# A change to a kernel

A Trainium2 kernel in raw Bass. Each change is traced through the code before it is run; then its result is given, and at the end why.

## The inputs

From the reference program:

~~~python
D_MODEL = 1024
BATCH = 1
SEQ = 4096
DEPTH = 1
N_META = 16
N_Q_HEADS = 8
N_KV_HEADS = 2
HEAD_DIM = 64
Q_GROUP = N_Q_HEADS // N_KV_HEADS
ATTN_DIM = N_Q_HEADS * HEAD_DIM
KV_DIM = N_KV_HEADS * HEAD_DIM
WINDOW = 128
BLK = 128
PAD = BLK - N_META
N_BUCKETS = 32
MAX_DISTANCE = 128
CONV_CH = D_MODEL // 2
CONV_W = 3
IN_PROJ = ATTN_DIM + 2 * KV_DIM + 3 * CONV_CH
MIX_DIM = ATTN_DIM + CONV_CH
SPLITS = (ATTN_DIM, ATTN_DIM + KV_DIM, ATTN_DIM + 2 * KV_DIM,
          ATTN_DIM + 2 * KV_DIM + CONV_CH, ATTN_DIM + 2 * KV_DIM + 2 * CONV_CH)
N_GROUPS = 4
EXPERTS_PER_GROUP = 8
N_EXPERTS = N_GROUPS * EXPERTS_PER_GROUP
TOP_K = 2
D_EXPERT = D_MODEL // 2
MOE_BLK = 128
EPS = 1e-6
NEG_INF = -1e30
kernel_name = 'hymba_swa_sink_shortconv_hier_moe'
_drawn_inputs = setup_inputs
def setup_inputs(seed: int = 0) -> dict:
    key = jax.random.key(seed)
    ks = jax.random.split(key, 20)
    f32 = jnp.float32
    def nrm(k, shape, scale):
        return jax.random.normal(k, shape, f32) * scale
    def gain(k, shape):
        return 1.0 + 0.02 * jax.random.normal(k, shape, f32)
    return {
        'x': nrm(ks[0], (BATCH, SEQ, D_MODEL), 1.0),
        'meta_tokens': nrm(ks[1], (N_META, D_MODEL), 1.0),
        'rel_bias': nrm(ks[2], (N_BUCKETS, N_Q_HEADS), 0.2),
        'mix_norm_g': gain(ks[3], (DEPTH, D_MODEL)),
        'w_in': nrm(ks[4], (DEPTH, D_MODEL, IN_PROJ), D_MODEL ** -0.5),
        'q_norm_g': gain(ks[5], (DEPTH, HEAD_DIM)),
        'k_norm_g': gain(ks[6], (DEPTH, HEAD_DIM)),
        'attn_sinks': nrm(ks[7], (DEPTH, N_Q_HEADS), 0.5),
        'conv_w': nrm(ks[8], (DEPTH, CONV_W, CONV_CH), CONV_W ** -0.5),
        'attn_out_norm_g': gain(ks[9], (DEPTH, ATTN_DIM)),
        'conv_out_norm_g': gain(ks[10], (DEPTH, CONV_CH)),
        'w_out': nrm(ks[11], (DEPTH, MIX_DIM, D_MODEL), MIX_DIM ** -0.5),
        'ffn_norm_g': gain(ks[12], (DEPTH, D_MODEL)),
        'w_group_router': nrm(ks[13], (DEPTH, D_MODEL, N_GROUPS), D_MODEL ** -0.5),
        'b_group_router': nrm(ks[14], (DEPTH, N_GROUPS), 0.01),
        'w_expert_router': nrm(ks[15], (DEPTH, D_MODEL, N_GROUPS, EXPERTS_PER_GROUP), D_MODEL ** -0.5),
        'b_expert_router': nrm(ks[16], (DEPTH, N_GROUPS, EXPERTS_PER_GROUP), 0.01),
        'w_gate': nrm(ks[17], (DEPTH, N_EXPERTS, D_MODEL, D_EXPERT), D_MODEL ** -0.5),
        'w_up': nrm(ks[18], (DEPTH, N_EXPERTS, D_MODEL, D_EXPERT), D_MODEL ** -0.5),
        'w_down': nrm(ks[19], (DEPTH, N_EXPERTS, D_EXPERT, D_MODEL), D_EXPERT ** -0.5),
    }
def setup_inputs(seed=0):
    import zlib
    import numpy as np
    out = dict(_drawn_inputs(seed))
    spreads = {}
    factors = {'q_norm_g': 2.948,
     'k_norm_g': 2.941,
     'attn_sinks': 64.0,
     'attn_out_norm_g': 11.251,
     'conv_out_norm_g': 10.965,
     'b_group_router': 25.205,
     'b_expert_router': 21.337,
     'ffn_norm_g': 6.099}
    for name, (base, spread) in spreads.items():
        noise = np.random.default_rng([zlib.crc32(name.encode()), seed]).standard_normal(out[name].shape)
        drawn = base * np.exp(spread * noise) if base else spread * noise
        out[name] = __import__('jax').numpy.asarray(drawn.astype(out[name].dtype))
    for name, factor in factors.items():
        out[name] = (out[name] * factor).astype(out[name].dtype)
    return out
~~~

## The kernel

This version passes the check below. Parts that the changes do not touch are left out, as marked.

~~~python
import math
from contextlib import ExitStack
import numpy as np
import concourse.bass as bass
from concourse import mybir
ALU = mybir.AluOpType
ACT = mybir.ActivationFunctionType
F32 = mybir.dt.float32
F32R = mybir.dt.float32r
F16 = mybir.dt.float16
BF16 = mybir.dt.bfloat16
I32 = mybir.dt.int32
AX = mybir.AxisListType.X
RMAX = bass.bass_isa.ReduceOp.max
P = 128
D = 1024
KD = D // P
# ... lines 18 to 20 left out
HEADS, KV, HD = 8, 2, 64
AD = HEADS * HD
CC = 512
IN = 2304
O_K, O_B, O_C, O_H = 512, 768, 1280, 1792
# ... lines 26 to 32 left out
XS = 256.0
PS = 2.0 ** 14
BW = 384
C_ID, C_TRI, C_ONE, C_W32, C_SLOT, C_W4, C_TOK, C_JUNK, C_EPS = 0, 128, 256, 384, 416, 448, 452, 453, 454
CW = 456
# ... lines 38 to 71 left out
    def __init__(self, sem, per=1, first=1):
        self.sem, self.per, self.first = sem, per, first
# ... lines 74 to 78 left out
def after(eng, signal, t, part=None):
    value = signal.at(t, part)
    if not isinstance(value, int) or value > 0:
        eng.wait_ge(signal.sem, value)
def hold(eng, passed):
    eng.sem_inc(passed, 1)
def build(nc, x, meta_tokens, rel_bias, mix_norm_g, w_in, q_norm_g, k_norm_g, attn_sinks, conv_w,
          attn_out_norm_g, conv_out_norm_g, w_out, ffn_norm_g, w_group_router, b_group_router,
          w_expert_router, b_expert_router, w_gate, w_up, w_down, consts, onehot, out):
    x2 = x.rearrange("b s d -> (b s) d")
    table = nc.dram_tensor("slot_table", [E * CAP, 2], I32).ap()
    hn_dram = nc.dram_tensor("hn_rows", [SEQ + P, D], F32).ap()
# ... lines 91 to 94 left out
    with ExitStack() as keep:
        def ksb(name, shape, dt):
            return keep.enter_context(nc.sbuf_tensor(name, shape, dt))
        cst = ksb("cst", [P, CW], F32)
        ident = cst[:, C_ID:C_ID + P]
        blocks_of = ksb("blocks_of", [P, 3 * E], I32)
        held = keep.enter_context(nc.semaphore("held"))
# ... lines 102 to 105 left out
        raw_in = {n: [keep.enter_context(nc.semaphore(f"raw_in_{n}_{p}")) for p in range(1 if n == "down" else 2)] for n in raw}
# ... lines 107 to 110 left out
        psA, psB, psC, psD, psE, psF, psG, psH = (
            keep.enter_context(nc.psum_tensor(f"ps{c}", [P, 512], F32)) for c in "ABCDEFGH")
        slots, slots_old = ksb("slots", [P, 4, 2], I32), ksb("slots_old", [P, 3, 2], I32)
        rows_of_y = ksb("rows_of_y", [P, 1], I32)
        rt_stat = ksb("rt_stat", [P, 9], F32)
# ... lines 116 to 141 left out
def mixer(nc, ctx, env):
# ... lines 143 to 145 left out
     cst, ident, blocks_of, held, wi_all, load_expert, raw, keep, rt_stat) = (env[n] for n in (
         "x2 meta_tokens rel_bias mix_norm_g w_in q_norm_g k_norm_g attn_sinks conv_w attn_out_norm_g "
         "conv_out_norm_g w_out ffn_norm_g w_group_router b_group_router w_expert_router b_expert_router "
         "consts onehot out table hn_dram u_dram band_dram bcast cst ident blocks_of held wi_all load_expert raw keep rt_stat").split())
    psA, psB, psC, psD, psE, psF, psG, psH = (env[f"ps{c}"] for c in "ABCDEFGH")
    def sb(name, shape, dt=F32):
        return ctx.enter_context(nc.sbuf_tensor(name, shape, dt))
    def sig(name, per=1, first=1):
        return Signal(keep.enter_context(nc.semaphore(name)), per, first)
# ... lines 155 to 163 left out
    g_mix, g_out = sb("g_mix", [P, KD]), sb("g_out", [P, KD])
    g_k = sb("g_k", [P, HD])
    scale_w = sb("scale_w", [P, 8])
    inv_in, inv_out = scale_w[:, 4:5], scale_w[:, 5:6]
    s_stat = sb("s_stat", [P, 8])
    s_scale, inv_s = s_stat[:, 4:5], s_stat[:, 5:6]
    xt, xres = sb("xt", [P, D]), sb("xres", [P, D])
    x16 = sb("x16", [P, 2, D], F16)
    both_xT = sb("both_xT", [P, 2, KD, P], F16)
    stat = sb("stat", [P, 64])
    qsq, ksq = sb("qsq", [P, AD]), sb("ksq", [P, KV * HD])
    qn, q16 = qsq, sb("q16", [P, HEADS, 2, HD], F16)
    kn, k16 = sb("kn", [P, KV, HD]), sb("k16", [P, 2, KV, 2, HD], F16)
    qT, kT = sb("qT", [P, HEADS, P], F16), sb("kT", [P, 2, KV, 2 * P], F16)
    vst, V = sb("vst", [P, KV, 2, HD], F16), sb("V", [P, 2, KV, 2, HD], F16)
    Cs, Bs, u = sb("Cs", [P, CC]), sb("Bs", [P, CC]), sb("u", [P, CC])
# ... lines 180 to 186 left out
    both_mT = sb("both_mT", [P, 2, KD, P], F16)
    h = sb("h", [P, D])
    both_hnT = w_out_split.spare(KD * P).bitcast(F16).rearrange("p (a k c) -> p a k c", a=2, k=KD)
    hn_halves = a[:].bitcast(F16), Cs[:].bitcast(F16)
    a_halves = m16[:, 0, 0:CC], m16[:, 1, 0:CC]
    q_rows = q16[:].rearrange("p h a d -> p (h a d)")
    def places(t):
        late = isinstance(t, int) and t >= TILES - 2
        own = isinstance(t, int) and t == TILES
# ... lines 196 to 201 stand in the diff
    both16 = sb("both16", [P, E], F16)
    running = sb("running", [P, E])
# ... lines 204 to 210 left out
    ss_x, r_x, ss_a, r_a, ss_c, r_c, ss_h, r_h = (stat[:, n:n + 1] for n in range(8))
    ln1 = [stat[:, 8 + n:9 + n] for n in range(4)]
    ss_q, ln_q, r_q = stat[:, 12:20], stat[:, 20:28], stat[:, 28:36]
    ss_k, ln_k, r_k = stat[:, 36:38], stat[:, 38:40], stat[:, 40:42]
    rx_x, rx_a, rx_c = (stat[:, 42 + n:43 + n] for n in range(3))
# ... lines 216 to 219 left out
    v_max, v_root, v_scale, inv_v = (v_stat[:, n:n + 1] for n in range(4))
    hn_scale, inv_rt, inv_hn = rt_stat[:, 4:5], rt_stat[:, 7:8], rt_stat[:, 8:9]
    w_sq = h[:].rearrange("p (k c) -> p k c", k=KD)
    O_V = O_K + KV * HD
    x_in, x_rs, x_hi_s, x_lo_s = sig("x_in", 16, 0), sig("x_rs", 4, 0), sig("x_hi_s", 1, 0), sig("x_lo_s", 1, 0)
    blank, xT_in = sig("blank", 1, 0), sig("xT_in", 32, 0)
    pq, pkv, pc, ph, pb = sig("pq"), sig("pkv", 1, 0), sig("pc", 1, 0), sig("ph", 1, 0), sig("pb")
    q_sq, q_ss, q_rs, q_n = sig("q_sq"), sig("q_ss"), sig("q_rs", 2), sig("q_n")
    q_hi, q_lo, qT_in = sig("q_hi"), sig("q_lo"), sig("qT_in", 16)
    k_sq, k_ss, k_rs, k_n = sig("k_sq", 1, 0), sig("k_ss", 1, 0), sig("k_rs", 2, 0), sig("k_n", 2, 0)
    k_hi, k_lo, kT_in, k_prev = sig("k_hi", 1, 0), sig("k_lo", 1, 0), sig("kT_in", 16, 0), sig("k_prev")
    v_sq, v_cols, v_bound, v_rooted, v_scaled = (sig(n).sem for n in "v_sq v_cols v_bound v_rooted v_scaled".split())
    v_hi, v_st, v_prev, v_cur = sig("v_hi", 1, 0), sig("v_st", 1, 0), sig("v_prev"), sig("v_cur", 1, 0)
    c_sb, u_s, u_out, um_in, b_sb = (
# ... lines 234 to 241 left out
    xres_in, h_ps, h_s, h_rs, hn_s = (
        sig("xres_in", 16), sig("h_ps", 2), sig("h_s", 2), sig("h_rs", 3), sig("hn_s"))
    rows_out, hn_out = sig("rows_out", 16), sig("hn_out", 16)
    hn_hi_s, hn_lo_s, hnT_in = sig("hn_hi_s"), sig("hn_lo_s"), sig("hnT_in", 32)
    lg_ps, cnt_ps = sig("lg_ps"), sig("cnt_ps")
    R1, R2 = 19, 10
# ... lines 248 to 255 stand in the diff
    l1_done, bound, all_bound, scaled, hi_done, lo_done = (
        {n: sig(f"{what}_{n}").sem for n in ("in", "out")} for what in
        ("l1_done", "bound", "all_bound", "scaled", "hi_done", "lo_done"))
    splits = {"in": w_in_split, "out": w_out_split}
    g_of = {"in": g_mix, "out": g_out}
    which_of = {"in": 0, "out": 1}
    FIRST_CHUNKS, LAST_CHUNKS = range(KD // 2), range(KD // 2, KD)
# ... lines 263 to 269 stand in the diff
    banks = (psA, psB, psC, psD, psE, psF, psG, psH)
    last = sig("last").sem
# ... lines 272 to 278 stand in the diff
    def live(t, lo, hi=TILES):
        return not isinstance(t, int) or lo <= t <= hi
    def sync(sp):
        def load_weights_in():
            for k in range(KD):
                sp.dma_start(w_in_split.raw(k), w_in[0, k * P:(k + 1) * P, :]).then_inc(w_chunk[k], 16)
# ... lines 285 to 302 stand in the diff
                sp.dma_start(w_rt[:, k, GROUPS:], w_expert_router[0, k * P:(k + 1) * P].rearrange(
                    "p g e -> p (g e)")).then_inc(small_in, 16)
        def seen(signal, t, part=None):
            after(sp, signal, t, part)
            hold(sp, held)
        def turn(signal, t, places, source, ready):
            seen(*ready)
            sp.dma_start_transpose(places, source).then_inc(signal.sem, 16)
        sp.dma_start(cst[:], consts).then_inc(cst_in, 16)
# ... lines 312 to 321 stand in the diff
                sp.dma_start(xt[P - N_META:P, :], meta_tokens).then_inc(x_in.sem, 16)
            else:
                seen(x_hi_s, t - 1)
                seen(x_lo_s, t - 1)
                sp.dma_start(xt[:], x2[bass.ds((t - 1) * P, P), :]).then_inc(x_in.sem, 16)
# ... lines 327 to 352 left out
        def turn_q(t):
            seen(s_ps, t - 1)
            seen(q_hi, t)
            turn(qT_in, t, qT[:], q_rows, (q_lo, t))
        def turn_k(t):
            seen(k_prev, t)
            seen(k_hi, t)
            turn(kT_in, t, kT[:].rearrange("p a v c -> p (a v) c")[:, :, P:],
                 k16[:].rearrange("p a v b d -> p (a v b d)"), (k_lo, t))
        def store_u(t):
            seen(u_s, t)
            sp.dma_start(u_dram[bass.ds(t * P, P), :], u[:]).then_inc(u_out.sem, 16)
# ... lines 365 to 367 left out
        def load_shifted(t):
            seen(u_out, t)
            seen(cv, t - 1, 5)
            for back in (1, 2):
                sp.dma_start(um[:, back - 1, :], u_dram[bass.ds(t * P - back, P), :]).then_inc(um_in.sem, 16)
        def body(t):
# ... lines 374 to 388 stand in the diff
                load_residual(t - 1)
            if attn:
# ... lines 391 to 400 left out
            if proj:
                turn_k(t + 1)
                store_u(t + 1)
            if attn:
# ... lines 405 to 410 stand in the diff
        load_residual(t - 2)
        turn_prob(t - 1)
        turn_c(t - 1)
        turn_q(t)
# ... lines 415 to 435 left out
    def tensor(pe):
        def split_mm(ps, left, name, n, fresh=False, chunks=range(KD), opens=0, closes=KD - 1):
            weights, width = splits[name], ps.shape[1]
            for k in chunks:
                if fresh:
                    part = 2 * k + 1 + int(n >= weights.cut)
                    pe.wait_ge(hi_done[name], part)
                    pe.wait_ge(lo_done[name], part)
                for j, (l, r) in enumerate(((0, 0), (0, 1), (1, 0))):
# ... lines 445 to 456 stand in the diff
            nc.tensor.matmul(banks[head][:, 0:BW], rbx[head // 4][0:BUCKETS + 1, head % 4 * P:(head % 4 + 1) * P], hot,
                             start=True, stop=True).then_inc(band_ps, 1)
        pe.wait_ge(cst_in, 16)
        def scores(t):
            after(pe, qT_in, t)
# ... lines 462 to 467 stand in the diff
                    after(pe, c_sb, t)
                if j == 3:
                    after(pe, u_s, t)
# ... lines 471 to 496 left out
        def project_q(t):
            after(pe, xT_in, t)
            after(pe, b_sb, t - 1)
            split_mm(psG[:, :], both_xT, "in", 0).then_inc(pq.sem, 1)
        def project_kv(t, routed):
            after(pe, xT_in, t)
            after(pe, k_n, t - 1)
# ... lines 504 to 520 stand in the diff
            after(pe, v_cur, t)
            after(pe, s_sb, t)
            for hd in range(HEADS):
                if hd % 4 == 0:
                    after(pe, probT_in[hd // 4], t)
                kv, ps, at = hd // 4, (psA, psB)[hd // 4], hd % 4 * P
                for c, half in ((0, 0), (0, 1), (1, 1), (1, 0)):
                    m = nc.tensor.matmul(ps[:, at:at + (P, HD)[half]], both_probT[:, half, hd, c, :],
                                         V[:, c, kv, 0:2 - half, :].rearrange("p a d -> p (a d)"),
                                         start=(c == 0 and half == 0), stop=(c == 1 and half == 0))
# ... lines 531 to 537 stand in the diff
            if live(newest, 0):
# ... lines 539 to 548 left out
        def project_b(t):
            after(pe, q_sq, t)
            after(pe, q_n, t)
            split_mm(psG[:, :], both_xT, "in", O_B).then_inc(pb.sem, 1)
        def body(t):
            proj, attn, res, count = live(t + 1, 0), live(t, 1), live(t - 1, 1), live(t - 2, 1)
            full = proj and live(t + 1, 1)
            if attn:
                scores(t)
            if count:
                counts_of(t - 2, t)
# ... lines 560 to 573 stand in the diff
                values(t)
            if full:
                project_h(t + 1)
            if res:
# ... lines 578 to 583 stand in the diff
        counts_of(t - 3, t - 1)
        out_half(t - 2, cT_in, LAST_CHUNKS)
# ... lines 586 to 604 left out
    def scalar(act):
        s = nc.scalar
        def rstd(signal, t, ss, ln, r, width, at=0):
            s.activation(ln, ss, ACT.Ln, bias=eps, scale=1.0 / width).then_inc(signal.sem, 1)
            after(act, signal, t, at + 1)
            s.activation(r, ln, ACT.Exp, scale=-0.5).then_inc(signal.sem, 1)
        def halve(signal, t, source, junk, ss, ln, r, rx, width, upper, done):
            s.activation(junk, source, ACT.Square, accum_out=ss).then_inc(signal.sem, 1)
            after(act, signal, t, 1)
            rstd(signal, t, ss, ln, r, width, 1)
            after(act, signal, t, 3)
# ... lines 616 to 624 stand in the diff
                    act.wait_ge(w_out_in, 16 * KD)
                if k:
                    act.wait_ge(l1_done[n], k)
                s.activation(unread, splits[n].raw(k), ACT.Abs,
                             accum_out=l1[:, which_of[n], k:k + 1]).then_inc(l1_done[n], 1)
        def split_hi(n, chunks):
            w = splits[n]
            act.wait_ge(scaled[n], 1)
            for k in chunks:
                for part in range(2):
# ... lines 635 to 637 left out
                    s.activation(w.half(0, k, lo, hi - lo), w.raw(k, lo, hi), ACT.Copy,
                                 scale=g_of[n][:, k:k + 1]).then_inc(hi_done[n], 1)
# ... lines 640 to 646 left out
        def weigh(t):
            for hd in range(HEADS):
# ... lines 649 to 652 left out
                if hd % 4 == 3:
# ... lines 654 to 656 left out
                    s.activation(prob16[:, 0, g * D:(g + 1) * D], prob_flat[:, g * D:(g + 1) * D], ACT.Copy,
                                 scale=PS).then_inc(p_hi.sem, 1)
            after(act, sink_ds, t)
            s.activation(sink_e, sink_d, ACT.Exp).then_inc(sink_es.sem, 1)
        def norm_c(t):
# ... lines 662 to 665 left out
            after(act, c_lo, t - 1)
# ... lines 667 to 675 stand in the diff
            after(act, a_lo, t)
            after(act, hnT_in, t - 1)
            if isinstance(t, int) and t == TILES - 2:
                after(act, xT_in, TILES)
            s.activation(upper.bitcast(BF16), h[:], ACT.Square, accum_out=ss_h).then_inc(h_rs.sem, 1)
# ... lines 681 to 683 left out
        def upper_hn(t):
            (upper, _), _, rows = places(t)
            after(act, hn_s, t)
            s.activation(upper, rows[:], ACT.Copy, scale=hn_scale).then_inc(hn_hi_s.sem, 1)
        def norm_q(t):
            after(act, pq, t)
            after(act, q_lo, t - 1)
            s.activation(qsq[:], psG[:, :], ACT.Square, scale=inv_in).then_inc(q_sq.sem, 1)
            after(act, q_ss, t)
            after(act, q_n, t - 1)
            rstd(q_rs, t, ss_q, ln_q, r_q, HD)
# ... lines 695 to 701 stand in the diff
                act.wait_ge(v_rooted, 1)
# ... lines 703 to 709 stand in the diff
            rstd(k_rs, t, ss_k, ln_k, r_k, HD)
        def upper_q(t):
            after(act, q_n, t)
            after(act, qT_in, t - 1)
            s.activation(q16[:, :, 0, :], qn[:].rearrange("p (h d) -> p h d", h=HEADS), ACT.Copy,
                         scale=XS).then_inc(q_hi.sem, 1)
        def upper_k(t):
            after(act, k_n, t)
            after(act, kT_in, t - 1)
            s.activation(k16[:, 0], kn[:].unsqueeze(2).to_broadcast([P, KV, 2, HD]), ACT.Copy).then_inc(k_hi.sem, 1)
        def drain_c(t, turned):
# ... lines 721 to 727 stand in the diff
            upper = places(t)[1][0]
# ... lines 729 to 739 left out
        def drain_b(t):
            after(act, pb, t)
            after(act, cv, t - 1)
            s.activation(Bs[:], psG[:, :], ACT.Copy, scale=inv_in).then_inc(b_sb.sem, 1)
# ... lines 744 to 753 stand in the diff
                split_hi("out", LAST_CHUNKS)
            if attn:
                norm_c(t)
            norm_x(t + 2)
            if res:
# ... lines 759 to 762 left out
            if proj:
                norm_kv(t + 1)
            if full:
                upper_q(t + 1)
# ... lines 767 to 773 stand in the diff
            if res:
# ... lines 775 to 782 stand in the diff
        norm_c(t - 1)
        norm_q(t)
        norm_kv(t)
        upper_q(t)
# ... lines 787 to 789 left out
        drain_c(t, t - 3)
# ... lines 791 to 802 left out
    def gpsimd(pool):
# ... lines 804 to 811 left out
        def all_partitions(n):
            pool.wait_ge(bound[n], 2 if n == "out" else 1)
            w = which_of[n]
            pool.partition_all_reduce(scale_w[:, 2 + w:3 + w], scale_w[:, w:w + 1], P, RMAX).then_inc(all_bound[n], 1)
        all_partitions("in")
        for part in range(2):
            pool.dma_start(table[part * E * CAP // 2:(part + 1) * E * CAP // 2].rearrange("(p r) w -> p (r w)", p=P),
                           fill.rearrange("p r j w -> p (r j w)")).then_inc(filled, 16)
        for c in range(2):
            pool.dma_start(hn_dram[SEQ:SEQ + P, c * CC:(c + 1) * CC], yc[:]).then_inc(zeroed, 16)
            pool.dma_start(out[SEQ:SEQ + P, c * CC:(c + 1) * CC], yc[:]).then_inc(zeroed, 16)
        pool.wait_ge(band_sb, HEADS)
        for place, head, n in band_places:
            pool.dma_start(band_dram[:, head * BW:(head + n) * BW], place[:, 0:n * BW]).then_inc(band_out, 16)
# ... lines 826 to 833 stand in the diff
            proj, attn, count = live(t + 1, 0), live(t, 1), live(t - 2, 1)
            if isinstance(t, int) and t == 1:
                pool.wait_ge(small_in, 16 * 21)
            if attn:
# ... lines 838 to 860 left out
            if proj:
                if live(t + 1, 1):
                    after(pool, o_ps, t)
                    after(pool, v_cur, t)
                    hold(pool, held)
                    g.tensor_copy(V[:, 0, :], V[:, 1, :]).then_inc(v_prev.sem, 1)
                    after(pool, v_prev, t + 1)
# ... lines 868 to 875 stand in the diff
        after(pool, listed, TILES)
    def vector(dve):
        v = nc.vector
        steps = [0]
        def set_up(ins):
            steps[0] += 1
            ins.then_inc(dve_step, 1)
            dve.wait_ge(dve_step, steps[0])
# ... lines 884 to 900 left out
        def scale_of_scores():
# ... lines 902 to 912 left out
            set_up(v.tensor_scalar(inv_s.bitcast(I32), bits[:, 1:2], float(-(16 << 23)), None, ALU.add))
# ... lines 914 to 920 stand in the diff
            v.tensor_scalar(sI[:, 4:5], v_root.bitcast(I32), 0x7F800000, None, ALU.bitwise_and).then_inc(v_scaled, 1)
# ... lines 922 to 924 left out
            v.tensor_scalar(v_scale.bitcast(I32), sI[:, 5:6], -1.0, float(239 << 23), ALU.mult, ALU.add).then_inc(v_scaled, 1)
            v.tensor_scalar(inv_v.bitcast(I32), sI[:, 5:6], float(1 << 23), None, ALU.add).then_inc(v_scaled, 1)
            dve.wait_ge(v_scaled, 4)
            v.tensor_scalar(inv_v, inv_v, inv_in, None, ALU.mult).then_inc(v_scaled, 1)
            dve.wait_ge(v_scaled, 5)
        def scales_of_router():
# ... lines 931 to 953 left out
        def scale_of(n):
# ... lines 955 to 967 left out
        def split_lo(n, chunks):
            w = splits[n]
            for k in chunks:
                for part in range(2):
                    lo, hi = w.cols(part)
                    dve.wait_ge(hi_done[n], 2 * k + part + 1)
                    v.scalar_tensor_tensor(w.half(1, k, lo, hi - lo), w.raw(k, lo, hi), g_of[n][:, k:k + 1],
                                           w.half(0, k, lo, hi - lo), ALU.mult, ALU.subtract).then_inc(lo_done[n], 1)
# ... lines 976 to 1037 left out
        def add_residual(t):
            rows = places(t)[2]
# ... lines 1040 to 1044 left out
            for n, ps in enumerate((psE, psF)):
                after(dve, h_ps, t, n + 1)
                c = slice(n * 512, (n + 1) * 512)
                v.scalar_tensor_tensor(h[:, c], ps[:, :], inv_out, rows[:, c], ALU.mult, ALU.add).then_inc(h_s.sem, 1)
        def lower_c(t):
            after(dve, c_hi, t)
# ... lines 1051 to 1057 stand in the diff
            v.tensor_copy(kT[:, :, :, 0:P], kT[:, :, :, P:]).then_inc(k_prev.sem, 1)
        def scale_hn(t):
            rows = places(t)[2]
            after(dve, h_s, t)
            after(dve, h_rs, t)
            v.scalar_tensor_tensor(rows[:], h[:], r_h, g_ffn[:], ALU.mult, ALU.mult).then_inc(hn_s.sem, 1)
        def lower_hn(t):
            (upper, lower), _, rows = places(t)
            after(dve, hn_hi_s, t)
            v.scalar_tensor_tensor(lower, rows[:], hn_scale, upper, ALU.mult, ALU.subtract).then_inc(hn_lo_s.sem, 1)
        def sum_q(t):
            after(dve, q_sq, t)
            after(dve, q_rs, t - 1)
            v.tensor_reduce(ss_q, qsq[:].rearrange("p (h d) -> p h d", h=HEADS), AX, ALU.add).then_inc(q_ss.sem, 1)
        def sum_k(t):
            after(dve, k_sq, t)
            after(dve, k_rs, t - 1)
# ... lines 1075 to 1081 stand in the diff
            v.scalar_tensor_tensor(qn[:].rearrange("p (h d) -> p h d", h=HEADS),
                                   psG[:, :].rearrange("p (h d) -> p h d", h=HEADS), inv_in,
                                   r_q.unsqueeze(2).to_broadcast([P, HEADS, HD]),
                                   ALU.mult, ALU.mult).then_inc(q_n.sem, 1)
# ... lines 1086 to 1092 stand in the diff
        def lower_q(t):
            after(dve, q_hi, t)
            v.scalar_tensor_tensor(q16[:, :, 1, :], qn[:].rearrange("p (h d) -> p h d", h=HEADS), XS,
                                   q16[:, :, 0, :], ALU.mult, ALU.subtract).then_inc(q_lo.sem, 1)
        def lower_k(t):
            after(dve, k_hi, t)
            v.tensor_tensor(k16[:, 1], kn[:].unsqueeze(2).to_broadcast([P, KV, 2, HD]), k16[:, 0],
                            ALU.subtract).then_inc(k_lo.sem, 1)
        def attended(t, turned):
# ... lines 1102 to 1113 left out
            v.tensor_tensor(a_heads, a_heads, den.unsqueeze(2).to_broadcast([P, HEADS, HD]), ALU.mult).then_inc(a_s.sem, 1)
        def conv_input(t):
            after(dve, ph, t)
# ... lines 1117 to 1123 stand in the diff
            v.scalar_tensor_tensor(lower, a[:], rx_a, upper, ALU.mult, ALU.subtract).then_inc(a_lo.sem, 1)
        def choose_experts(t):
# ... lines 1126 to 1155 left out
            after(dve, cnt_ps, t - 1)
            step(v.tensor_tensor(both16[:], hot1[:], hot2[:], ALU.add))
# ... lines 1158 to 1176 stand in the diff
            if count:
                place_tokens(t - 2)
            if res:
                add_residual(t - 1)
            if attn:
                lower_c(t)
            lower_x(t + 2)
# ... lines 1184 to 1187 left out
                lower_hn(t - 1)
            if full:
# ... lines 1190 to 1197 stand in the diff
            if proj:
                scale_k(t + 1)
            if full:
                lower_q(t + 1)
            if proj:
# ... lines 1203 to 1210 stand in the diff
            if attn:
# ... lines 1212 to 1217 stand in the diff
        place_tokens(t - 3)
        lower_prob(t - 1)
        lower_c(t - 1)
        keep_keys(t)
# ... lines 1222 to 1281 left out
def experts(nc, ctx, env):
    out, table, hn_dram, cst, ident, blocks_of, held, raw, raw_in, load_expert, keep, mixed = (env[n] for n in (
        "out table hn_dram cst ident blocks_of held raw raw_in load_expert keep mixed").split())
    slots, slots_old, rows_of_y, rt_stat, own, wi_flat = (env[n] for n in (
        "slots", "slots_old", "rows_of_y", "rt_stat", "own", "wi_flat"))
    psA, psB, psC, psD, psE, psF, psG, psH = (env[f"ps{c}"] for c in "ABCDEFGH")
    def sb(name, shape, dt=F32):
        return ctx.enter_context(nc.sbuf_tensor(name, shape, dt))
    def sem(name):
        return keep.enter_context(nc.semaphore(name))
# ... lines 1292 to 1305 left out
    def chunk(t, c):
        return t[:, c * (8 // CHUNKS):(c + 1) * (8 // CHUNKS), :].rearrange("p k n -> p (k n)")
# ... lines 1308 to 1465 left out
        def split_mm(ps, l_k, left, right, r_k):
            for n, k in enumerate(l_k):
                for j, (l, r) in enumerate(((left[0], right[0]), (left[0], right[1]), (left[1], right[0]))):
                    m = nc.tensor.matmul(ps[:, :], l[:, k, :], r[:, r_k[n], :], start=(n == 0 and j == 0),
                                         stop=(n == len(l_k) - 1 and j == 2))
            return m
# ... lines 1472 to 1553 left out
        def turn(b):
            act.wait_ge(aT_ps, b)
            act.wait_ge(y_ps, 2 * b + 2)
            s.activation(aT_hi[:].rearrange("p k c -> p (k c)"), psE[:, :], ACT.Copy).then_inc(aT_hi_s, 1)
        def turn_x(b):
            if not (isinstance(b, int) and b == 0):
                act.wait_ge(up_ps, b)
            for h, ps in enumerate((psC, psD)):
                act.wait_ge(xgT_ps, 2 * b + h + 1)
                s.activation(gT_hi[:, 4 * h:4 * h + 4, :].rearrange("p k c -> p (k c)"), ps[:, :],
                             ACT.Copy, scale=hn_scale).then_inc(xgT_hi, 1)
# ... lines 1565 to 1663 left out
        def turn(b):
            dve.wait_ge(aT_hi_s, b)
            v.tensor_tensor(aT_lo[:].rearrange("p k c -> p (k c)"), psE[:, :],
                            aT_hi[:].rearrange("p k c -> p (k c)").bitcast(F32), ALU.subtract).then_inc(aT_lo_s, 1)
        def turn_x(b):
            for h, ps in enumerate((psC, psD)):
                dve.wait_ge(xgT_hi, 2 * b + h + 1)
                hold(dve, held)
                v.scalar_tensor_tensor(gT_lo[:, 4 * h:4 * h + 4, :].rearrange("p k c -> p (k c)"), ps[:, :], hn_scale,
                                       gT_hi[:, 4 * h:4 * h + 4, :].rearrange("p k c -> p (k c)"),
                                       ALU.mult, ALU.subtract).then_inc(xgT_lo, 1)
# ... lines 1675 to 1728 left out
~~~

## The check

Each version is built for the chip and then run in the instruction-level simulator with its race detector on. The run must end, and the outputs must be finite and agree with the reference within bounds. A version can fail by a data race, a semaphore race, a deadlock, NaN or inf, wrong values, a read of memory that it has not written, or a refusal by the build. The simulator fills memory that was never written with NaN and refuses most reads of bytes that still belong to an earlier tile.

## Change 1, to the kernel above

~~~diff
--- before.py
+++ after.py
@@ -196,6 +196,11 @@
         return ((x16[:, 0], x16[:, 1]) if late else hn_halves,
                 (q_rows[:, 0:CC], q_rows[:, CC:]) if late and t > TILES - 2 else a_halves,
                 xt if own else xres)
+    x_halves = x16[:, 0], x16[:, 1]
+    def rows_of_x(t):
+        return hn_halves if isinstance(t, int) and t == 1 else x_halves
+    def banks_of(t):
+        return (psE, psA, psB) if isinstance(t, int) and t == 0 else (psH, psC, psD)
     lgb, lm, cand = sb("lgb", [P, GROUPS + E]), sb("lm", [P, E]), sb("cand", [P, E])
     oh4, pen4 = sb("oh4", [P, GROUPS]), sb("pen4", [P, GROUPS])
     hot1, hot2, rank = sb("hot1", [P, E]), sb("hot2", [P, E]), sb("rank", [P, E])
@@ -248,8 +253,8 @@
     rt1, rt2, rt_e = sig("rt1", R1), sig("rt2", R2), sig("rt_e", 2)
     listed = sig("listed", 32)
     hot2_s, counted = sig("hot2_s"), sig("counted", 2)
-    (small_in, g_in, cst_in, hot_in, dve_step, pool_step, spread, band_ps, band_sb, band_out, band_in, filled,
-     zeroed) = (sig(n).sem for n in "small_in g_in cst_in hot_in dve_step pool_step spread band_ps band_sb "
+    (small_in, g_in, g_mix_in, g_out_in, cst_in, hot_in, dve_step, pool_step, spread, band_ps, band_sb, band_out, band_in, filled,
+     zeroed) = (sig(n).sem for n in "small_in g_in g_mix_in g_out_in cst_in hot_in dve_step pool_step spread band_ps band_sb "
                 "band_out band_in filled zeroed".split())
     w_chunk = [sig(f"w_in_{k}").sem for k in range(KD)]
     w_out_in = sig("w_out_in").sem
@@ -263,7 +268,7 @@
     l1 = sb("l1", [P, 2, 2 * KD])
     sI = sb("sI", [P, 8], I32)
     hot, rb = h[0:BUCKETS + 1, 0:BW], h[0:BUCKETS + 1, 512:520]
-    rbx, gk = (a, Cs), qsq[:, 0:2 * HD]
+    rbx, gk = (a, Cs), Bs[:, 0:2 * HD]
     band_rest = prob16[:].rearrange("p a n -> p (a n)").bitcast(F32)
     pad_mask = band_rest[0:1, 3 * BW:3 * BW + 2 * P]
     band_places = [(prob_flat, 0, 5), (band_rest, 5, 3)]
@@ -272,7 +277,7 @@
     planned = 18
     LAST = TILES
     def schedule(eng, body):
-        for t in range(-2, 3):
+        for t in range(1, 3):
             body(t)
         with eng.Fori(3, LAST - 1) as t:
             body(t)
@@ -285,18 +290,20 @@
         def load_weights_out():
             for k in range(KD):
                 sp.dma_start(w_out_split.raw(k), w_out[0, k * P:(k + 1) * P, :]).then_inc(w_out_in, 16)
-        def load_gains():
-            sp.dma_start(g_mix[:], mix_norm_g.rearrange("o (k p) -> p (o k)", p=P), allow_slow_non_contiguous=True).then_inc(g_in, 16)
-            sp.dma_start(g_out[:, 0:4], attn_out_norm_g.rearrange("o (k p) -> p (o k)", p=P), allow_slow_non_contiguous=True).then_inc(g_in, 16)
-            sp.dma_start(g_out[:, 4:8], conv_out_norm_g.rearrange("o (k p) -> p (o k)", p=P), allow_slow_non_contiguous=True).then_inc(g_in, 16)
+        def load_gains_in():
+            sp.dma_start(g_mix[:], mix_norm_g.rearrange("o (k p) -> p (o k)", p=P), allow_slow_non_contiguous=True).then_inc(g_mix_in, 16)
             sp.dma_start(gk[:, 0:HD], bcast(q_norm_g, HD)).then_inc(g_in, 16)
             sp.dma_start(gk[:, HD:], bcast(k_norm_g, HD)).then_inc(g_in, 16)
+        def load_gains_out():
+            sp.dma_start(g_out[:, 0:4], attn_out_norm_g.rearrange("o (k p) -> p (o k)", p=P), allow_slow_non_contiguous=True).then_inc(g_out_in, 16)
+            sp.dma_start(g_out[:, 4:8], conv_out_norm_g.rearrange("o (k p) -> p (o k)", p=P), allow_slow_non_contiguous=True).then_inc(g_out_in, 16)
         def load_small():
             sp.dma_start(sinks[:], bcast(attn_sinks, HEADS)).then_inc(small_in, 16)
             sp.dma_start(b_rt[:, 0:GROUPS], bcast(b_group_router, GROUPS)).then_inc(small_in, 16)
             sp.dma_start(b_rt[:, GROUPS:], bcast(b_expert_router, E)).then_inc(small_in, 16)
             sp.dma_start(g_ffn[:], bcast(ffn_norm_g, D)).then_inc(small_in, 16)
             sp.dma_start(w_cv[:].rearrange("p a c -> p (a c)"), bcast(conv_w, 3 * CC)).then_inc(small_in, 16)
+        def load_router():
             sp.wait_ge(band_out, 16 * len(band_places))
             for k in range(KD):
                 sp.dma_start(w_rt[:, k, 0:GROUPS], w_group_router[0, k * P:(k + 1) * P, :]).then_inc(small_in, 16)
@@ -312,10 +319,14 @@
         sp.dma_start(hot, onehot).then_inc(hot_in, 16)
         sp.dma_start(rb[0:BUCKETS, :], rel_bias).then_inc(hot_in, 16)
         def turn_x(t):
-            seen(ph, t - 1)
-            seen(pb, t - 1)
-            turn(xT_in, t, both_xT[:, 0], x16[:, 0], (x_hi_s, t))
-            turn(xT_in, t, both_xT[:, 1], x16[:, 1], (x_lo_s, t))
+            if not (isinstance(t, int) and t == 1):
+                seen(ph, t - 1)
+                seen(pb, t - 1)
+            turn(xT_in, t, both_xT[:, 0], rows_of_x(t)[0], (x_hi_s, t))
+            turn(xT_in, t, both_xT[:, 1], rows_of_x(t)[1], (x_lo_s, t))
+        def turn_meta():
+            turn(xT_in, 0, both_mT[:, 0], x16[:, 0], (x_hi_s, 0))
+            turn(xT_in, 0, both_mT[:, 1], x16[:, 1], (x_lo_s, 0))
         def load_x(t):
             if isinstance(t, int) and t == 0:
                 sp.wait_ge(blank.sem, 1)
@@ -374,15 +385,10 @@
             first = isinstance(t, int)
             proj, attn, res = live(t + 1, 0), live(t, 1), live(t - 1, 1)
             full = proj and live(t + 1, 1)
-            if proj:
+            if proj and not (first and t == 1):
                 turn_x(t + 1)
-            load_x(t + 2)
-            if first and t == -2:
-                load_weights_in()
-                load_gains()
-            if first and t == -1:
-                load_weights_out()
-                load_small()
+            if not (first and t == 1):
+                load_x(t + 2)
             if first and t == 2:
                 sp.wait_ge(filled, 32)
             if res:
@@ -405,6 +411,24 @@
                 turn_a(t)
             if full:
                 load_shifted(t + 1)
+        load_x(0)
+        load_weights_in()
+        load_gains_in()
+        turn_meta()
+        load_small()
+        turn_x(1)
+        load_x(2)
+        load_weights_out()
+        load_gains_out()
+        load_router()
+        turn_k(0)
+        turn_q(1)
+        turn_k(1)
+        store_u(0)
+        turn_x(2)
+        load_x(3)
+        store_u(1)
+        load_shifted(1)
         schedule(sp, body)
         t = LAST
         turn_x(t)
@@ -445,12 +469,23 @@
                     m = nc.tensor.matmul(ps, left[:, l, k, :], weights.half(r, k, n, width),
                                          start=(k == opens and j == 0), stop=(k == closes and j == 2))
             return m
-        def first_projection():
-            for k in range(KD):
-                for signal, ps, n in ((pkv, psH[:, 0:256], O_K), (pc, psC[:, :], O_C), (ph, psD[:, :], O_H)):
-                    m = split_mm(ps, both_xT, "in", n, True, (k,))
+        def first_projections():
+            def chunk(k, rows, groups):
+                for signal, ps, n in groups:
+                    m = split_mm(ps, rows, "in", n, True, (k,))
                     if k == KD - 1:
                         m.then_inc(signal.sem, 1)
+            of_meta = ((pkv, psE[:, 0:256], O_K), (pc, psA[:, :], O_C), (ph, psB[:, :], O_H))
+            of_first = ((pq, psG[:, :], 0), (pkv, psH[:, 0:256], O_K))
+            ahead = 2
+            after(pe, xT_in, 0)
+            for k in range(KD + ahead):
+                if k < KD:
+                    chunk(k, both_mT, of_meta)
+                if k == ahead:
+                    after(pe, xT_in, 1)
+                if k >= ahead:
+                    chunk(k - ahead, both_xT, of_first)
         pe.wait_ge(hot_in, 32)
         for head in range(HEADS):
             pe.wait_ge(spread, 2 + head // 4)
@@ -462,6 +497,9 @@
             after(pe, kT_in, t)
             after(pe, k_prev, t)
             after(pe, a_s, t - 1)
+            if isinstance(t, int) and t == 1:
+                after(pe, c_sb, 0)
+                after(pe, u_s, 0)
             for j, ps in enumerate((psA, psB, psC, psD)):
                 first = isinstance(t, int) and t == 1
                 if j == 2:
@@ -504,17 +542,15 @@
             after(pe, v_st, t - 1)
             after(pe, rt2, routed)
             after(pe, counted, routed)
-            if isinstance(t, int) and t == 0:
-                first_projection()
-            else:
-                split_mm(psH[:, 0:256], both_xT, "in", O_K).then_inc(pkv.sem, 1)
+            split_mm(psH[:, 0:256], both_xT, "in", O_K).then_inc(pkv.sem, 1)
         def bound_values():
             for k in range(KD):
                 pe.wait_ge(v_sq, k + 1)
-                m = nc.tensor.matmul(psG[:, 0:P], cst[:, C_ONE:C_ONE + P], w_sq[:, k, :], start=(k == 0), stop=(k == KD - 1))
+                m = nc.tensor.matmul(psF[:, 0:P], cst[:, C_ONE:C_ONE + P], w_sq[:, k, :], start=(k == 0), stop=(k == KD - 1))
             m.then_inc(v_cols, 1)
         def project_c(t):
-            after(pe, c_sb, t - 1)
+            if not (isinstance(t, int) and t == 1):
+                after(pe, c_sb, t - 1)
             after(pe, s_sb, t - 1)
             split_mm(psC[:, :], both_xT, "in", O_C).then_inc(pc.sem, 1)
         def values(t):
@@ -531,7 +567,8 @@
             m.then_inc(o_ps.sem, 1)
         def project_h(t):
             after(pe, s_sb, t - 1)
-            after(pe, u_s, t - 1)
+            if not (isinstance(t, int) and t == 1):
+                after(pe, u_s, t - 1)
             split_mm(psD[:, :], both_xT, "in", O_H).then_inc(ph.sem, 1)
         def route(t, newest):
             after(pe, hnT_in, t)
@@ -560,14 +597,10 @@
             if res:
                 out_half(t - 1, cT_in, LAST_CHUNKS)
                 out_half(t - 1, aT_in, FIRST_CHUNKS)
-            if isinstance(t, int) and t == -1:
-                pe.wait_ge(band_sb, HEADS)
             if full:
                 project_q(t + 1)
             if proj:
                 project_kv(t + 1, t - 2)
-            if isinstance(t, int) and t == -1:
-                bound_values()
             if full:
                 project_c(t + 1)
             if attn:
@@ -578,6 +611,12 @@
                 route(t - 1, t + 1)
             if full:
                 project_b(t + 1)
+        pe.wait_ge(band_sb, HEADS)
+        first_projections()
+        bound_values()
+        project_c(1)
+        project_h(1)
+        project_b(1)
         schedule(pe, body)
         t = LAST
         scores(t - 1)
@@ -616,9 +655,9 @@
             s.activation(rx, r, ACT.Copy, scale=XS).then_inc(signal.sem, 1)
             after(act, signal, t, 4)
             s.activation(upper, source, ACT.Copy, scale=rx).then_inc(done.sem, 1)
-        def bounds(n):
+        def bounds(n, chunks=range(KD)):
             unread = splits[n].slots[:, 0, 0:splits[n].n].bitcast(BF16)
-            for k in range(KD):
+            for k in chunks:
                 if n == "in":
                     act.wait_ge(w_chunk[k], 16)
                 else:
@@ -667,9 +706,13 @@
             halve(c_rs, t, yc[:], m16[:, 0, CC:].bitcast(BF16), ss_c, ln1[2], r_c, rx_c, CC, m16[:, 0, CC:], c_hi)
         def norm_x(t):
             after(act, x_in, t)
+            upper = rows_of_x(t)[0]
             after(act, x_lo_s, t - 1)
-            after(act, xT_in, t - 1)
-            halve(x_rs, t, xt[:], x16[:, 0].bitcast(BF16), ss_x, ln1[0], r_x, rx_x, D, x16[:, 0], x_hi_s)
+            if isinstance(t, int) and t == 1:
+                act.wait_ge(band_ps, HEADS)
+            else:
+                after(act, xT_in, t - 1)
+            halve(x_rs, t, xt[:], upper.bitcast(BF16), ss_x, ln1[0], r_x, rx_x, D, upper, x_hi_s)
         def norm_h(t):
             upper = places(t)[0][0]
             after(act, h_s, t)
@@ -695,7 +738,8 @@
         def norm_kv(t):
             after(act, pkv, t)
             after(act, k_ss, t - 1)
-            s.activation(ksq[:], psH[:, 0:P], ACT.Square, scale=inv_in).then_inc(k_sq.sem, 1)
+            ps = banks_of(t)[0]
+            s.activation(ksq[:], ps[:, 0:P], ACT.Square, scale=inv_in).then_inc(k_sq.sem, 1)
             if isinstance(t, int) and t == 0:
                 act.wait_ge(v_bound, 2)
                 s.activation(v_root, v_max, ACT.Ln).then_inc(v_rooted, 1)
@@ -703,7 +747,7 @@
                 s.activation(v_root, v_root, ACT.Exp, scale=0.5).then_inc(v_rooted, 1)
                 act.wait_ge(v_scaled, 5)
             after(act, v_cur, t - 1)
-            s.activation(vst[:, :, 0, :], psH[:, P:2 * P].rearrange("p (h d) -> p h d", h=KV), ACT.Copy,
+            s.activation(vst[:, :, 0, :], ps[:, P:2 * P].rearrange("p (h d) -> p h d", h=KV), ACT.Copy,
                          scale=v_scale).then_inc(v_hi.sem, 1)
             after(act, k_ss, t)
             after(act, k_n, t - 1)
@@ -721,7 +765,9 @@
             after(act, pc, t)
             after(act, u_s, t - 1)
             after(act, hnT_in, turned)
-            s.activation(Cs[:], psC[:, :], ACT.Copy, scale=inv_in).then_inc(c_sb.sem, 1)
+            if isinstance(t, int) and t == 0:
+                after(act, xT_in, 1)
+            s.activation(Cs[:], banks_of(t)[1][:, :], ACT.Copy, scale=inv_in).then_inc(c_sb.sem, 1)
         def norm_a(t):
             after(act, a_s, t)
             after(act, a_lo, t - 1)
@@ -744,10 +790,6 @@
         def body(t):
             proj, attn, res = live(t + 1, 0), live(t, 1), live(t - 1, 1)
             full = proj and live(t + 1, 1)
-            if isinstance(t, int) and t == -1:
-                split_hi("in", range(KD))
-            if isinstance(t, int) and t == 0:
-                bounds("out")
             if attn:
                 weigh(t)
             if isinstance(t, int) and t == 1:
@@ -767,7 +809,7 @@
             if proj:
                 upper_k(t + 1)
                 drain_c(t + 1, t - 1)
-            if isinstance(t, int) and t == 0:
+            if isinstance(t, int) and t == 1:
                 split_hi("out", FIRST_CHUNKS)
             if attn:
                 norm_a(t)
@@ -775,8 +817,29 @@
                 weigh_groups(t - 1)
             if full:
                 drain_b(t + 1)
-            if isinstance(t, int) and t == -2:
-                bounds("in")
+        norm_x(0)
+        bounds("in", FIRST_CHUNKS)
+        after(act, x_hi_s, 0)
+        after(act, x_lo_s, 0)
+        hold(act, held)
+        act.dma_start(xt[:], x2[0:P, :]).then_inc(x_in.sem, 16)
+        bounds("in", LAST_CHUNKS)
+        norm_x(1)
+        split_hi("in", range(KD))
+        norm_x(2)
+        norm_q(1)
+        bounds("out", range(0, 2))
+        norm_kv(0)
+        bounds("out", range(2, 4))
+        upper_k(0)
+        upper_q(1)
+        norm_kv(1)
+        bounds("out", range(4, 6))
+        upper_k(1)
+        drain_c(0, -2)
+        bounds("out", range(6, KD))
+        drain_c(1, -1)
+        drain_b(1)
         schedule(act, body)
         t = LAST
         weigh(t - 1)
@@ -826,8 +889,6 @@
         pool.wait_ge(band_out, 16 * len(band_places))
         pool.dma_start(bias[:], bass.AP(band_dram.tensor, band_dram.offset + P - 1,
                                         [[HEADS * BW - 1, P], [BW, HEADS], [1, 2 * P]])).then_inc(band_in, 16)
-        pool.wait_ge(bound["out"], 1)
-        pool.partition_all_reduce(rt_stat[:, 2:3], rt_stat[:, 0:1], P, RMAX).then_inc(all_bound["out"], 1)
         pool.wait_ge(zeroed, 64)
         pool.wait_ge(band_in, 16)
         def body(t):
@@ -868,8 +929,11 @@
                 after(pool, v_st, t + 1)
                 hold(pool, held)
                 g.tensor_copy(V[:, 1, :], vst[:]).then_inc(v_cur.sem, 1)
-            if isinstance(t, int) and t == 0:
-                all_partitions("out")
+        body(-1)
+        body(0)
+        pool.wait_ge(bound["out"], 1)
+        pool.partition_all_reduce(rt_stat[:, 2:3], rt_stat[:, 0:1], P, RMAX).then_inc(all_bound["out"], 1)
+        all_partitions("out")
         schedule(pool, body)
         for t in range(LAST - 1, LAST + 3):
             body(t)
@@ -914,7 +978,7 @@
             set_up(v.tensor_scalar(g_k[:], g_k[:], k_scale, None, ALU.mult))
         def scale_of_values():
             dve.wait_ge(v_cols, 1)
-            v.tensor_reduce(v_max, psG[:, 0:P], AX, ALU.max).then_inc(v_bound, 1)
+            v.tensor_reduce(v_max, psF[:, 0:P], AX, ALU.max).then_inc(v_bound, 1)
             dve.wait_ge(v_bound, 1)
             v.tensor_scalar(v_max, v_max, 1e-35, None, ALU.max).then_inc(v_bound, 1)
             dve.wait_ge(v_rooted, 2)
@@ -1051,7 +1115,8 @@
             v.scalar_tensor_tensor(m16[:, 1, CC:], yc[:], rx_c, m16[:, 0, CC:], ALU.mult, ALU.subtract).then_inc(c_lo.sem, 1)
         def lower_x(t):
             after(dve, x_hi_s, t)
-            v.scalar_tensor_tensor(x16[:, 1], xt[:], rx_x, x16[:, 0], ALU.mult, ALU.subtract).then_inc(x_lo_s.sem, 1)
+            upper, lower = rows_of_x(t)
+            v.scalar_tensor_tensor(lower, xt[:], rx_x, upper, ALU.mult, ALU.subtract).then_inc(x_lo_s.sem, 1)
         def keep_keys(t):
             after(dve, kT_in, t - 1)
             after(dve, s_ps, t - 1)
@@ -1075,7 +1140,7 @@
             v.tensor_reduce(ss_k, ksq[:].rearrange("p (h d) -> p h d", h=KV), AX, ALU.add).then_inc(k_ss.sem, 1)
         def lower_v(t):
             after(dve, v_hi, t)
-            v.scalar_tensor_tensor(vst[:, :, 1, :], psH[:, P:2 * P].rearrange("p (h d) -> p h d", h=KV), v_scale,
+            v.scalar_tensor_tensor(vst[:, :, 1, :], banks_of(t)[0][:, P:2 * P].rearrange("p (h d) -> p h d", h=KV), v_scale,
                                    vst[:, :, 0, :], ALU.mult, ALU.subtract).then_inc(v_st.sem, 1)
         def scale_q(t):
             after(dve, q_rs, t)
@@ -1086,7 +1151,7 @@
         def scale_k(t):
             after(dve, k_rs, t)
             after(dve, k_hi, t - 1)
-            v.scalar_tensor_tensor(kn[:], psH[:, 0:P].rearrange("p (h d) -> p h d", h=KV), inv_in,
+            v.scalar_tensor_tensor(kn[:], banks_of(t)[0][:, 0:P].rearrange("p (h d) -> p h d", h=KV), inv_in,
                                    r_k.unsqueeze(2).to_broadcast([P, KV, HD]), ALU.mult, ALU.mult).then_inc(k_n.sem, 1)
             after(dve, k_n, t, 1)
             v.tensor_tensor(kn[:], kn[:], g_k[:].unsqueeze(1).to_broadcast([P, KV, HD]), ALU.mult).then_inc(k_n.sem, 1)
@@ -1117,7 +1182,7 @@
             after(dve, c_sb, t)
             after(dve, u_out, t - 1)
             after(dve, cv, t - 1, 1)
-            v.scalar_tensor_tensor(u[:], psD[:, :], inv_in, Cs[:], ALU.mult, ALU.mult).then_inc(u_s.sem, 1)
+            v.scalar_tensor_tensor(u[:], banks_of(t)[2][:, :], inv_in, Cs[:], ALU.mult, ALU.mult).then_inc(u_s.sem, 1)
         def lower_a(t):
             upper, lower = places(t)[1]
             after(dve, a_hi, t)
@@ -1158,19 +1223,16 @@
         def body(t):
             proj, attn, res, count = live(t + 1, 0), live(t, 1), live(t - 1, 1), live(t - 2, 1)
             full = proj and live(t + 1, 1)
-            if isinstance(t, int) and t == -1:
-                dve.wait_ge(g_in, 16 * 5)
-                scale_of("in")
-                split_lo("in", range(KD))
-                scale_of_scores()
-            if isinstance(t, int) and t == 0:
-                scales_of_router()
             if isinstance(t, int) and t == 1:
                 dve.wait_ge(band_in, 16)
                 set_up(v.tensor_scalar(bias[:].rearrange("p h c -> p (h c)"), bias[:].rearrange("p h c -> p (h c)"),
                                        s_scale, None, ALU.mult))
             if attn:
                 top_scores(t)
+            if isinstance(t, int) and t == 1:
+                dve.wait_ge(g_out_in, 32)
+                scale_of("out")
+            if attn:
                 lower_prob(t)
             if isinstance(t, int) and t == 1:
                 split_lo("out", LAST_CHUNKS)
@@ -1190,8 +1252,6 @@
                 sum_q(t + 1)
             if proj:
                 sum_k(t + 1)
-                if isinstance(t, int) and t == -1:
-                    scale_of_values()
                 lower_v(t + 1)
             if full:
                 scale_q(t + 1)
@@ -1203,8 +1263,7 @@
                 lower_k(t + 1)
             if attn:
                 attended(t, t - 1)
-            if isinstance(t, int) and t == 0:
-                scale_of("out")
+            if isinstance(t, int) and t == 1:
                 split_lo("out", FIRST_CHUNKS)
             if proj:
                 conv_input(t + 1)
@@ -1212,6 +1271,30 @@
                 lower_a(t)
             if res:
                 choose_experts(t - 1)
+        lower_x(0)
+        dve.wait_ge(g_mix_in, 16)
+        scale_of("in")
+        lower_x(1)
+        split_lo("in", range(KD))
+        dve.wait_ge(g_in, 32)
+        scale_of_scores()
+        lower_x(2)
+        sum_q(1)
+        sum_k(0)
+        scale_of_values()
+        lower_v(0)
+        scale_q(1)
+        scale_k(0)
+        lower_k(0)
+        lower_q(1)
+        sum_k(1)
+        lower_v(1)
+        scale_k(1)
+        keep_keys(1)
+        lower_k(1)
+        conv_input(0)
+        scales_of_router()
+        conv_input(1)
         schedule(dve, body)
         t = LAST
         top_scores(t - 1)
~~~

### Trace

1. Hunks in order.
- `rows_of_x` puts tile 1's split rows in `a`/`Cs`. `banks_of` puts tile 0 in psE, psA, psB.
- New semaphores `g_mix_in`, `g_out_in`. `gk` moves from `qsq` to `Bs`.
- `schedule` starts at 1, not -2.
- SP: gains split in two, router loads separate, `turn_x(1)` without its two `seen` calls, new `turn_meta` into `both_mT`, explicit prologue.
- PE: `first_projections` over psE, psA, psB, psG, psH. `bound_values` goes to psF. `scores(1)` gains two waits, while `project_c(1)` and `project_h(1)` lose one each.
- ACT: `bounds` by chunks, `norm_x(1)` waits on `band_ps` in place of `xT_in`, x tile 1 is loaded by an ACT DMA, new prologue.
- Pool: `body(-1)`, `body(0)`, then the two "out" reductions.
- DVE: psF and `banks_of` reads, prologue, `scale_of("out")` inside `body(1)`.

2. Is `gk` in `Bs` overwritten before it is read? The gain DMAs post `g_in`, 2 × 16 = 32, and DVE waits 32 before `scale_of_scores()`. `drain_b(1)` writes `Bs` after `pb`(1). `project_b(1)` waits `q_n`(1), which DVE posts in `scale_q(1)`, after `scale_of_scores` in its queue. Closed. `g_mix_in` 16 precedes `scale_of("in")`, and `g_out_in` 32 (two DMAs) precedes `scale_of("out")`. Both counts agree.

3. `a` and `Cs` are also `rbx`, read by the band matmuls. `norm_x(1)` has `act.wait_ge(band_ps, HEADS)`, so all eight reads have finished. The shapes fit: 512 fp32 columns are 1024 fp16. `drain_c(0)` overwrites `Cs` only after `after(act, xT_in, 1)`, value 64, so both transposes of each tile have landed. `a` is next written after values that depend on PE, which itself waits `xT_in`(1).

4. PSUM. PE waits `band_sb` HEADS before `first_projections()`, which frees all eight banks. Each of the five groups has its own bank and starts at k == 0, so no `first_mm` clears another group's bits. psF holds only the column sums until `scale_of_values` reads it. psA (meta C) is read by `drain_c(0)` and psB by `conv_input(0)`. `scores(1)` waits `c_sb`(0) and `u_s`(0) before its loop, and for psC and psD it waits `c_sb`(1) and `u_s`(1). psE's readers are `norm_kv(0)`, `lower_v(0)` and `scale_k(0)`. The next printed psE user, `add_residual`'s input, comes with t = 2 behind later work of those engines. No conflict found.

5. x tile loading. `load_x(0)` gives `x_in` 16. ACT waits `x_hi_s`(0) and `x_lo_s`(0) before its DMA gives 32. Those follow the wait for 16, so the increments of the two tiles cannot overlap. `load_x(2)` waits `x_hi_s`(1) and `x_lo_s`(1), and `load_x(3)` the same for 2. `body(1)` skips `turn_x(2)` and `load_x(3)`, which the prologue issued. The counts agree.

6. Deadlock in the prologue?
- DVE `scale_of("in")` needs ACT's LAST chunks, which need only the weights and the ACT DMA; ACT needs `lower_x(0)`, ahead of it on DVE.
- `bounds("out", ...)` needs `load_weights_out`, behind `load_x(2)`, which needs only `lower_x(1)`.
- `norm_kv(0)` waits `v_bound` 2. `scale_of_values` waits `v_cols`, whose PE matmuls need no later ACT work by the printed lines. It then waits `v_rooted`, which ACT posts between.
- SP `turn_x(2)` needs `ph`(1) and `pb`(1); `project_b(1)` needs `q_n`(1). That is reachable.
- Pool runs `body(-1)` and `body(0)` needing `v_st`(0) and (1), both ahead of `scales_of_router` on DVE. Then `all_partitions("out")` holds Pool until `scale_of("out")`, after `top_scores(1)`. Whether `top_scores` needs Pool is in left-out lines. `small_in` totals 5 + 16 = 21 DMAs, as waited.

7. `u` and `u_dram`: `conv_input(1)` waits `u_out`(0), so `store_u(0)` has landed before `u` is rewritten and before `store_u(1)` increments the same semaphore. `kT_in`: `upper_k(1)` waits `kT_in`(0) before it posts `k_hi`(1), so `turn_k(1)` starts after the first has completed.

8. The same question for `xT_in`, `sig("xT_in", 32, 0)`. `turn_meta` issues two transposes, +16 each, total 32. `turn_x(1)` issues two more, total 64. PE runs `after(pe, xT_in, 0)`, a wait for 32, then reads `both_mT`. Can tile 1's increments help meet 32? Before the change `norm_x(1)` ran `after(act, xT_in, t - 1)`, so `x_hi_s`(1), and with it the next transposes, came after 32 had been reached.

9. Now for t == 1 that wait is replaced by `band_ps`, and `turn_x(1)` also skips `seen(ph, 0)` and `seen(pb, 0)`. What remains before its first transpose is `seen` of `x_hi_s`(1). That follows `x_in`(1), `x_lo_s`(0), `band_ps` and the `l1_done` chain of `bounds("in")`. The band matmuls wait `hot_in`, `spread` and `cst_in` and come before PE's `xT_in` wait. `x_lo_s`(1) follows `scale_of("in")`: `g_mix_in` and the bound reductions. None of these depends on completion of `turn_meta`.

10. Does the SP queue order them? The Trainium skill's DMA page says completion is not FIFO per issuing engine, and that two DMAs in flight on one semaphore let a wait for the earlier pass on the later's increments. It asks for one semaphore per in-flight slot. So 32 can be reached by, say, 16 from one meta transpose and 16 from tile 1's. PE would then read `both_mT` partly unlanded. In time, the weight chunk loads and `bounds("in")` make this unlikely to happen, so values would probably be right, but nothing proves the order. Both transposes of one tile share a wait for their total, which is harmless. Here the total belongs to tile 0 alone.

11. `both_mT` reuse: the first write by `turn_c` or `turn_a` in `body(1)` comes behind `conv_input(0)`, which waited `ph`(0), the last meta matmul. Closed.

12. Weighing. Bank moves, aliases, gains and loads close on printed waits. The wait for `xT_in` 32 does not: increments from `turn_x(1)` are unordered with it on every schedule. The likely report is a semaphore race at PE's first wait on the transposes. The remaining doubts are whether the detector treats transposes on one SP queue as ordered, in which case the version would probably pass, and the unseen body of `top_scores`.

Verdict before the run: it fails with a semaphore race (chance of passing: 36 in 100).

### Result

The version failed with a semaphore race.

~~~text
SemaphoreRace: PE (I-706) waits for semaphore $111 xT_in >= 32, which can be met by SP (I-70) (incremented it to 16), SP (I-73) (incremented it to 32) and also by SP (I-73) (incremented it to 32), SP (I-81) (incremented it to 48): on hardware the wait may pass after either.
~~~

## Trying a fix

Steps 8 to 10 found this: I-70 and I-73 are the transposes of `turn_meta`, I-81 the first of `turn_x(1)`, I-706 PE's wait for tile 0. A repair can order I-81 after `xT_in` 32; an SP wait before `turn_x(1)` does so and keeps all counts.

~~~diff
--- before.py
+++ after.py
@@ -417,4 +417,5 @@
         turn_meta()
         load_small()
+        seen(xT_in, 0)
         turn_x(1)
         load_x(2)
~~~

SP now passes 32 only when both meta transposes have landed, since no later increment has been issued. Tile 1's increments thus follow those that PE's wait counted. `turn_x(2)` already follows `pb`(1), hence 64. The new wait needs only transposes already issued, so it adds no deadlock, and `held` gains one increment. The main risk is a second fault hidden so far, in the reordered prologue or in left-out lines such as `top_scores` and `scales_of_router`. Chance of passing: 75 in 100.

The patched version deadlocked.

~~~text
DeadlockException: Deadlock detected!
simulate(): machine quiescent with 23 timeline(s) still parked — deadlock:
  core 0 I-1171: parked on SemWait { wait: SyncWait { sync_type: semaphore, id: 117, ant_name: Some("q_sq"), wait_mode: sem_ge_imm, wait_value: Some(2), wait_reg: None }, receive_overhead_ns: 12 }
  core 0 I-179: parked on SemWait { wait: SyncWait { sync_type: semaphore, id: 165, ant_name: Some("c_hi"), wait_mode: sem_ge_imm, wait_value: Some(1), wait_reg: None }, receive_overhead_ns: 0 }
  core 0 I-4589: parked on SemWait { wait: SyncWait { sync_type: semaphore, id: 222, ant_name: Some("lo_done_out"), wait_mode: sem_ge_imm, wait_value: Some(7), wait_reg: None }, receive_overhead_ns: 8 }
  core 0 I-4591: parked on DeviceAcquire { device: Engine { engine: Activation, component: WAIT_STAGE }, role: OTHER, parts: DeviceParts { mask: 65535, mode: 0 } }
[cut]
~~~

### A second try, on top of the first

The race is gone; a fault it hid shows. The message, which is cut, parks I-4589 on `lo_done_out` >= 7. Only the split of w_out counts it: 2 × 3 + 1, so the second part of chunk 3 is missing; likely a left-out line of `split_hi` makes chunk 4 wait for it. Change 1 moved the FIRST halves from t == 0 to t == 1, on both engines behind the LAST ones already there. The printed lines close the circle: `split_lo` wants `hi_done` 9 for chunk 4, while chunks 0 to 3 come later in both queues. `norm_c(1)` and `norm_q(2)` stand behind that on ACT, hence `c_hi` 1 and `q_sq` 2. Chunks must run in ascending order after `scale_of("out")`. Splitting all eight at the early place does this and adds no second meeting of ACT and DVE.

~~~diff
--- before.py
+++ after.py
@@ -795,5 +795,5 @@
                 weigh(t)
             if isinstance(t, int) and t == 1:
-                split_hi("out", LAST_CHUNKS)
+                split_hi("out", range(KD))
             if attn:
                 norm_c(t)
@@ -811,6 +811,4 @@
                 upper_k(t + 1)
                 drain_c(t + 1, t - 1)
-            if isinstance(t, int) and t == 1:
-                split_hi("out", FIRST_CHUNKS)
             if attn:
                 norm_a(t)
@@ -1237,5 +1235,5 @@
                 lower_prob(t)
             if isinstance(t, int) and t == 1:
-                split_lo("out", LAST_CHUNKS)
+                split_lo("out", range(KD))
             if count:
                 place_tokens(t - 2)
@@ -1265,6 +1263,4 @@
             if attn:
                 attended(t, t - 1)
-            if isinstance(t, int) and t == 1:
-                split_lo("out", FIRST_CHUNKS)
             if proj:
                 conv_input(t + 1)
~~~

ACT splits after `weigh(1)`, DVE after `scale_of("out")` and `lower_prob(1)`, so the scale exists and neither waits for work behind the other. Chunks 0 to 7 ascend, both counts reach 16, and `out_half` of tile 1 comes only in `body(2)`. The split uses the same ascending chunk order as "in", which already ran. What remains is a further hidden race in the steady tiles or in left-out lines. Chance of passing: 77 in 100.

The patched version passed the check.

The run confirms both repairs together. The wait before `turn_x(1)` and the ascending split cure the faults (not run on a chip). Given up is the split in two stages: all eight chunks stand before `norm_c(1)`. "so the second part of chunk 3 is missing" is false: 7 counts chunk 3's first part. The wait in `split_hi` is a guess at left-out lines, marked as likely.

## Why change 1 failed

The deciding rule is on the Trainium skill's DMA page: with two DMAs in flight on one semaphore, a wait for the earlier can pass on the later's increments. Before the change, `norm_x`'s `after(act, xT_in, t - 1)` kept them apart.

The second fault has its own rule: `hi_done` and `lo_done` are plain counts, and a wait of the form 2k + part + 1 means chunk k only if the chunks run in ascending order. FIRST in `body(0)` and LAST in `body(1)` gave that order before.

A chip could be harmed by the race too: PE could read unlanded bytes of `both_mT`, though the long weight path may make it rare (not run). The deadlock lies in the counts themselves, so a chip would be expected to hang as well (not run).

The trace in hindsight. The forecast was right, for the right cause: steps 8 to 10 found the pair. Step 12 is false where it says that the version would probably pass if the race were not flagged: the first try's run deadlocked in `body(1)`. Step 6 checked the prologue and Pool's wait for `scale_of("out")` in `body(1)`, but not the chunk order of the "out" split there. The patched version splits chunks 0 to 7 in order on both engines. Step 9 is false where it counts `cst_in` among the waits of the band matmuls: the printed `pe.wait_ge(cst_in, 16)` stands after them, which leaves its conclusion as it was. Step 10's timing remark is a guess. The result settles the doubt about one SP queue; `top_scores` rested on left-out lines, and the passing run closes it.

To carry over. When a prologue is unrolled and a wait between two DMAs on one semaphore is dropped, check that the later one cannot be issued before the earlier total is reached. When split work moves between loop trips, recount waits that assume chunk order.
